# A change to a kernel

A Trainium2 kernel in Tile for eight cores. Each change is traced through the code before it is run; then its result is given, and at the end why.

## The inputs

From the reference program:

~~~python
D_MODEL = 1024
BATCH = 1
SEQ = 256
DEPTH = 1
DEC_BATCH = 1
DEC_SEQ = 1024
PAST_LEN = 128
N_GROUPS = 4
D_POOL = D_MODEL
D_CONV = D_MODEL
D_FNET = D_MODEL
G_POOL = D_POOL // N_GROUPS
G_FNET = D_FNET // N_GROUPS
POOL_WINDOWS = (2, 4, 8, 16)
CONV_WIDTH = 31
CONV_PAD = CONV_WIDTH // 2
D_FF = 4 * D_MODEL
D_PLE = 256
N_BRANCH = 3
D_IN = D_POOL + 2 * D_CONV + D_FNET + N_BRANCH * D_MODEL
SPLITS = (D_POOL, D_POOL + 2 * D_CONV, D_POOL + 2 * D_CONV + D_FNET)
EPS = 1e-6
kernel_name = "hybrid_pool_conv_fourier_encoder"
_first_inputs = setup_float32
_narrow_inputs = setup_float32
~~~

The reference program's inputs, by name, type and shape, before any split over the cores:

~~~text
x_prompt: bfloat16 [1, 256, 1024]
x_sample: bfloat16 [1, 1024, 1024]
p_prompt: bfloat16 [1, 1, 256, 256]
p_sample: bfloat16 [1, 1, 1024, 256]
norm_mix_g: bfloat16 [1, 1024]
w_in: bfloat16 [1, 1024, 7168]
b_gate: bfloat16 [1, 3072]
pool_w: bfloat16 [1, 4, 256, 256]
pool_scale: bfloat16 [1, 1024]
conv_w: bfloat16 [1, 31, 1024]
conv_b: bfloat16 [1, 1024]
conv_ln_g: bfloat16 [1, 1024]
conv_ln_b: bfloat16 [1, 1024]
conv_out_w: bfloat16 [1, 1024, 1024]
fnet_w: bfloat16 [1, 4, 256, 256]
w_o: bfloat16 [1, 1024, 1024]
norm_ff_g: bfloat16 [1, 1024]
w_ff1: bfloat16 [1, 1024, 4096]
w_ff2: bfloat16 [1, 4096, 1024]
norm_ple_g: bfloat16 [1, 1024]
w_ple_gate: bfloat16 [1, 1024, 1024]
w_ple_proj: bfloat16 [1, 256, 1024]
final_norm_g: bfloat16 [1024]
~~~

## The kernel

This version passes the check below.

~~~python
import numpy as np
import ml_dtypes
from concourse import mybir
import concourse.bass as bass
from concourse.libnrt import get_dma_mask_from_physical, PhysicalAddress, logical_to_physical_core_id
BF = mybir.dt.bfloat16
F32 = mybir.dt.float32
ACTF = mybir.ActivationFunctionType
ALU = mybir.AluOpType
A8 = ("core_a", "core_b", "hbm")
GROUPS = [list(range(8))]
EPS = 1e-6
NS, NP = 1024, 256
SPLITS = [(0, 96), (96, 128), (128, 160)]
HALVES = [(0, 96), (96, 160)]
def input_shard_spec():
    return {
        "x_prompt": (None, A8, None),
        "x_sample": (None, A8, None),
        "p_prompt": (None, None, A8, None),
        "p_sample": (None, None, A8, None),
        "conv_w": (None, None, A8),
        "conv_b": (None, A8),
        "fnet_w": (None, ("core_a", "core_b"), None, None),
    }
def _tables():
    bf = ml_dtypes.bfloat16
    ident = np.zeros((128, 160), np.float32)
    ident[np.arange(128), np.arange(128)] = 1.0
    ident[np.arange(128), 128 + np.arange(128) % 32] = 1.0
    c = np.arange(256)
    ang = 2 * np.pi * ((c[:, None] * c[None, :]) % 256) / 256
    chan = np.stack([np.cos(ang), np.sin(ang)], axis=1) / 16.0
    def seq(n):
        half = n // 2
        t = np.arange(half)
        per = []
        for h in range(2):
            k = 2 * np.arange(half) + h
            a = 2 * np.pi * ((t[:, None] * k[None, :]) % n) / n
            per.append(np.stack([np.cos(a), -np.sin(a)], axis=1) / np.sqrt(n))
        return np.stack(per)
    t = np.arange(NS // 2)
    half = np.zeros((2, NS // 2, 2, 257), np.float64)
    for h in range(2):
        k = 2 * (np.arange(257) - h) + h
        a = 2 * np.pi * ((t[:, None] * k[None, :]) % NS) / NS
        half[h, :, 0], half[h, :, 1] = np.cos(a) / np.sqrt(NS), np.sin(a) / np.sqrt(NS)
    half[1, :, :, 0] = 0.0
    core = np.zeros((8, 40), np.float32)
    for p in range(8):
        g, h = p // 2, p % 2
        w = 2 << g
        core[p, 0] = 1.0 / w
        core[p, 1] = 1.0 if h == 0 else -1.0
        t = np.arange(16)
        lo = np.maximum(t - w // 2, 0)
        core[p, 8:16] = (w / (t + w // 2 - 1 - lo + 1))[:8]
        e = np.arange(8)
        hi = np.minimum(e + w // 2 - 1, 7)
        core[p, 16:24] = w / (hi - (e - w // 2) + 1)
    blk = (np.arange(128)[:, None] // 4 == np.arange(32)[None, :]).astype(np.float32)
    return (blk, ident.astype(bf), chan.astype(bf), half.astype(bf), seq(NP).astype(bf), core)
I32 = mybir.dt.int32
ET = mybir.EngineType
def kernel(tc, ins, outs):
    nc = tc.nc
    V, S, T, G = nc.vector, nc.scalar, nc.tensor, nc.gpsimd
    t_blk, t_id, t_chan, t_seq_s, t_seq_p, t_core = _tables()
    c_blk = nc.inline_tensor(t_blk, name="c_blk")
    c_id = nc.inline_tensor(t_id, name="c_ident")
    c_chan = nc.inline_tensor(t_chan, name="c_chan")
    c_ss = nc.inline_tensor(t_seq_s, name="c_seqs")
    c_sp = nc.inline_tensor(t_seq_p, name="c_seqp")
    c_core = nc.inline_tensor(t_core, name="c_core")
    w_in = ins["w_in"][0]
    w_in_k = w_in.rearrange("(k p) n -> p k n", p=128)
    SY = mybir.DependencyInfo(mybir.DependencyClass.Sync, mybir.DependencyReason.DATA)
    issued = []
    DEPTH = 5
    with (
        tc.manual_schedule(engines={ET.PE, ET.Activation, ET.DVE, ET.SP, ET.Pool}),
        tc.sbuf_pool(name="const", bufs=1) as cst,
        tc.sbuf_pool(name="wstream", bufs=10) as wst,
        tc.psum_pool(name="ps", bufs=6) as psp,
        tc.psum_pool(name="pst", bufs=2) as pst,
        tc.sbuf_pool(name="persist", bufs=1) as per,
    ):
        def load(out, src, throttle=False):
            i = nc.sync.dma_start(out=out, in_=src)
            if throttle:
                if len(issued) >= DEPTH:
                    tc.add_manual_dep(i.ins, issued[-DEPTH].ins.name, SY, reason="bounded prefetch")
                issued.append(i)
            return i
        idm = cst.tile([128, 160], BF, name="idm")
        ident = idm[:, 0:128]
        rowsA = cst.tile([40, 128], BF, name="rowsA")
        rowsB = cst.tile([72, 128], BF, name="rowsB")
        corec = cst.tile([128, 40], F32, name="corec")
        warm = cst.tile([128, 2], F32, name="warm")
        epsm = cst.tile([128, 4], F32, name="epsm")
        onesm = cst.tile([128, 128], BF, name="onesm")
        r8 = lambda name: ins[name][0].rearrange("(k p) -> k p", p=128)
        xq = wst.tile([128, 4, 1024], BF, name="wchunk")
        xo_s, xn_s, xo_p, xn_p = xq[:, 0, :], xq[:, 1, :], xq[0:32, 2, :], xq[0:32, 3, :]
        load(xo_s, ins["x_sample"][0])
        blk = cst.tile([128, 32], F32, name="blk")
        early = wst.tile([128, 16, 256], BF, name="wchunk")
        fw, chm = early[:, 0:2, :], early[:, 2:6, :].rearrange("p (k s) n -> p k s n", k=2)
        xp4, junk = early[:, 6, :], early[:, 7, :]
        load(xp4, ins["x_prompt"][0].rearrange("r (c f) -> (r c) f", c=4))
        S.dma_start(out=idm[:], in_=c_id[:])
        load(xo_p, ins["x_prompt"][0])
        S.dma_start(out=rowsA[0:8, :], in_=r8("norm_mix_g"))
        G.dma_start(out=rowsA[8:39, :], in_=ins["conv_w"][0])
        G.dma_start(out=blk[:], in_=c_blk[:])
        G.dma_start(out=rowsA[39:40, :], in_=ins["conv_b"][:])
        G.dma_start(out=fw, in_=ins["fnet_w"][0, 0].rearrange("(k p) n -> p k n", p=128))
        G.dma_start(out=chm, in_=c_chan[:].rearrange("(k p) s n -> p k s n", p=128))
        spid = nc.sync.partition_id()
        wz = cst.tile([128, 512], BF, name="wz")
        V.memset(warm[:], 0.0)
        V.memset(wz[:], 0.0)
        S.activation(warm[:, 1:2], warm[:, 0:1], ACTF.Sigmoid)
        G.memset(epsm[:], -0.5)
        G.memset(onesm[:], 1.0 / 1024)
        identF = cst.tile([128, 128], F32, name="identF")
        onesF = cst.tile([128, 128], F32, name="onesF")
        G.memset(onesF[:], 1.0)
        chunks = {}
        def wload(key, src, pool=None, name="wchunk"):
            t = (pool or wst).tile([128, 8, 512], BF, name=name)
            for h in range(4):
                load(t[:, 2 * h:2 * h + 2, :], src[:, 2 * h:2 * h + 2, :], True)
            chunks[key] = t
        hT = per.tile([128, 8, 160], F32, name="hT")
        xg = per.tile([128, 8, 160], BF, name="xg")
        gates = per.tile([128, 24, 160], BF, name="gates")
        ppj = per.tile([128, 8, 160], BF, name="ppj")
        vA = per.tile([128, 40], F32, name="vA")
        vB = per.tile([128, 72], F32, name="vB")
        pT = per.tile([128, 2, 160], BF, name="pT")
        ppw = per.tile([128, 2, 1024], BF, name="ppw")
        plw = per.tile([128, 4, 2, 256], BF, name="plw")
        poolR = per.tile([128, 8, 160], BF, name="poolR")
        convR = per.tile([128, 8, 160], BF, name="convR")
        fR = per.tile([128, 8, 2, 80], BF, name="fR")
        vg = lambda k: vA[:, k:k + 1]
        vb = lambda i: vB[:, i:i + 1]
        kview = lambda name: ins[name][0].rearrange("(k p) n -> p k n", p=128)
        def gate_tiles(ms):
            for m3 in range(0, len(ms), 3):
                grp3 = ms[m3:m3 + 3]
                ps = psp.tile([128, 3, 160], F32, name="mm")
                for q, m in enumerate(grp3):
                    w = chunks[("g", m // 4)]
                    for k in range(8):
                        T.matmul(ps[:, q, :], lhsT=w[:, k, (m % 4) * 128:(m % 4) * 128 + 128], rhs=xg[:, k, :], start=(k == 0), stop=(k == 7))
                for q, m in enumerate(grp3):
                    S.activation(gates[:, m, :], ps[:, q, :], ACTF.Sigmoid, bias=vb(m))
        with tc.sbuf_pool(name="stage1", bufs=1) as s1:
          with tc.sbuf_pool(name="stage1x", bufs=1) as sx:
            PIECES = [(0, 1), (1, 2), (3, 2), (5, 3)]
            XP = [sx.tile([128, 8, nk, 160], BF, name="xp%d" % i) for i, (k0, nk) in enumerate(PIECES)]
            xf = sx.tile([128, 8, 4, 160], BF, name="xf")
            wfn = sx.tile([128, 8, 256], BF, name="wfn")
            wmix = sx.tile([128, 8, 3, 128], BF, name="wmix")
            xch = tc.collective(replica_groups=GROUPS, shared_outs=[t[:] for t in XP], sems=len(PIECES))
            ccx = xch.__enter__()
            def xcols(k, c0, n):
                i = next(i for i, (k0, nk) in enumerate(PIECES) if k0 <= k < k0 + nk)
                t = XP[i][:, :, k - PIECES[i][0], :]
                if c0 >= 1024:
                    return t[:, :, 128:160]
                return t[:, c0 // 128:(c0 + n) // 128, 0:128]
            tsp = s1.tile([128, 2, 128], BF, name="tsp")
            tss = s1.tile([128, 4, 2, 257], BF, name="tss")
            po_s = s1.tile([128, 256], BF, name="po_s")
            po_p = s1.tile([32, 256], BF, name="po_p")
            def mload(a):
                return load(wmix[:, :, a, :], w_in_k[:, :, bass.ds((1024, 2048, 0)[a] + spid * 128, 128)])
            mload(1)
            mload(0)
            load(corec[:], c_core[bass.ds(spid, 1), :].broadcast_to([128, 40]))
            ss = s1.tile([128, 3], F32, name="ss")
            ms = s1.tile([128, 2], F32, name="ms")
            rs = s1.tile([128, 2], F32, name="rs")
            sig = sx.tile([128, 1280], BF, name="sig")
            vpad = s1.tile([128, 1360], BF, name="vpad")
            upad = s1.tile([128, 1313], BF, name="upad")
            mch = s1.tile([128, 2, 512], BF, name="mch")
            uf = s1.tile([128, 2, 640], BF, name="uf")
            wp = s1.tile([128, 4, 8], BF, name="wp")
            dw = s1.tile([128, 32, 32], BF, name="dw")
            RW = 1328
            rep = [s1.tile([128, RW], BF, name="rep%d" % r) for r in range(4)]
            def stage1(a, c0, n):
                ps = psp.tile([128, 512], F32, name="mm")
                for k in range(8):
                    T.matmul(ps[:, :n], lhsT=wmix[:, k, a, :], rhs=xcols(k, c0, n), start=(k == 0), stop=(k == 7))
                return ps
            def fproj(c0, n):
                for cb in range(2):
                    ps = psp.tile([128, 512], F32, name="mm")
                    for k in range(8):
                        T.matmul(ps[:, :n], lhsT=wfn[:, k, cb * 128:(cb + 1) * 128], rhs=xf[:, k, :, 0:128] if n == 512 else xf[:, k, :, 128:160], start=(k == 0), stop=(k == 7))
                    S.copy(uf[:, cb, c0:c0 + n], ps[:, :n])
            def repc(eng, r, j):
                d, s_ = rep[r][32 * j:32 * j + 32, :], vpad[32 * r:32 * r + 32, 8 * j:8 * j + RW]
                (S.copy if eng is S else eng.tensor_copy)(d, s_)
            wps = psp.tile([128, 512], F32, name="mm")
            def warm_pe(n):
                for _ in range(n):
                    T.matmul(wps[:], lhsT=wz[:, 0:128], rhs=wz[:], start=True, stop=True)
            warm_pe(6)
            V.memset(ss[:], 0.0)
            V.memset(ms[:], 1.0)
            V.memset(wp[:], 0.0)
            S.activation(xn_s[:, 0:640], xo_s[:, 0:640], ACTF.Square, scale=1.0 / 32, accum_out=ss[:, 0:1])
            V.scalar_tensor_tensor(out=xn_s[:, 640:1024], in0=xo_s[:, 640:1024], scalar=1.0 / 1024, in1=xo_s[:, 640:1024], op0=ALU.mult, op1=ALU.mult, accum_out=ss[:, 1:2])
            V.scalar_tensor_tensor(out=junk, in0=xp4, scalar=1.0 / 1024, in1=xp4, op0=ALU.mult, op1=ALU.mult, accum_out=ss[:, 2:3])
            rt_s = psp.tile([128, 8, 128], BF, name="mm")
            rt_p = psp.tile([128, 8, 32], BF, name="mm")
            for k in range(4):
                T.transpose(rt_s[:, k, :], xo_s[:, k * 128:(k + 1) * 128], ident)
            sp_ = pst.tile([128, 1], F32, name="tp")
            T.matmul(sp_[:32, :], lhsT=blk[:], rhs=ss[:, 2:3], start=True, stop=True)
            for k in range(4, 8):
                T.transpose(rt_s[:, k, :], xo_s[:, k * 128:(k + 1) * 128], ident)
            for k in range(8):
                T.transpose(rt_p[:, k, :], xo_p[:, k * 128:(k + 1) * 128], ident[:32, :32])
            vp = pst.tile([128, 128], BF, name="tp")
            T.transpose(vp[:, 0:40], rowsA[:], ident[:40, :40])
            V.tensor_scalar(out=ms[:, 0:1], in0=ss[:, 0:1], scalar1=ss[:, 1:2], scalar2=EPS, op0=ALU.add, op1=ALU.add)
            V.tensor_scalar(out=ms[0:32, 1:2], in0=sp_[:32, :], scalar1=EPS, scalar2=None, op0=ALU.add)
            G.tensor_tensor(out=rs[:], in0=ms[:], in1=epsm[:, 0:2], op=ALU.pow)
            for (t, a, b) in ((vpad, 0, 15), (vpad, 1039, 1054), (vpad, 1310, 1360), (upad, 0, 9), (upad, 1033, 1049), (upad, 1305, 1313)):
                G.memset(t[:, a:b], 0.0)
            S.copy(hT[:, :, 0:128], rt_s[:])
            def chan_mix(cb):
                pm = psp.tile([128, 512], F32, name="mm")
                for s in range(2):
                    for kb in range(2):
                        T.matmul(pm[:, s * 256:(s + 1) * 256], lhsT=chm[:, kb, s, cb * 128:(cb + 1) * 128], rhs=fw[:, kb, :],
                                 start=(kb == 0), stop=(kb == 1))
                return pm
            V.tensor_scalar(out=xn_s, in0=xo_s, scalar1=rs[:, 0:1], scalar2=None, op0=ALU.mult)
            V.tensor_scalar(out=xn_p, in0=xo_p, scalar1=rs[0:32, 1:2], scalar2=None, op0=ALU.mult)
            V.tensor_copy(vA[:], vp[:, 0:40])
            tn_s = [pst.tile([128, 4, 128], BF, name="tp"), psp.tile([128, 4, 128], BF, name="mm")]
            tn_p = pst.tile([128, 8, 32], BF, name="tp")
            for k in range(4):
                T.transpose(tn_s[0][:, k, :], xn_s[:, k * 128:(k + 1) * 128], ident)
            for k in range(8):
                T.transpose(tn_p[:, k, :], xn_p[:, k * 128:(k + 1) * 128], ident[:32, :32])
            for k in range(4, 8):
                T.transpose(tn_s[1][:, k - 4, :], xn_s[:, k * 128:(k + 1) * 128], ident)
            gbc = lambda k0, nk, n: vA[:, k0:k0 + nk].unsqueeze(2).broadcast_to([128, nk, n])
            V.tensor_tensor(out=xg[:, 0:1, 0:128], in0=tn_s[0][:, 0:1, :], in1=gbc(0, 1, 128), op=ALU.mult)
            V.tensor_tensor(out=xg[:, :, 128:160], in0=tn_p[:], in1=gbc(0, 8, 32), op=ALU.mult)
            V.tensor_tensor(out=xg[:, 1:4, 0:128], in0=tn_s[0][:, 1:4, :], in1=gbc(1, 3, 128), op=ALU.mult)
            for k in range(4, 8):
                late = S.activation(xg[:, k, 0:128], tn_s[1][:, k - 4, :], ACTF.Copy, scale=vg(k))
            pm0 = chan_mix(0)
            pm1 = chan_mix(1)
            S.copy(hT[:, :, 128:160], rt_p[:])
            S.copy(mch[:, 0, :], pm0[:])
            S.copy(mch[:, 1, :], pm1[:])
            first = mload(2)
            tc.add_manual_dep(first.ins, late.ins.name, SY, reason="the token exchange goes first")
            load(wfn[:], w_in_k[:, :, bass.ds(3072 + (spid >> 1) * 256, 256)])
            gview = lambda m: w_in_k[:, :, 4096 + m * 512:4096 + (m + 1) * 512]
            rowB = ((0, "b_gate", 24), (24, "pool_scale", 8), (32, "conv_ln_g", 8), (40, "conv_ln_b", 8), (48, "norm_ff_g", 8), (56, "norm_ple_g", 8), (64, "final_norm_g", 8))
            def bload(eng, i):
                r0, name, n = rowB[i]
                src = ins[name][:].rearrange("(k p) -> k p", p=128) if name == "final_norm_g" else r8(name)
                eng.dma_start(out=rowsB[r0:r0 + n, :], in_=src)
            bload(nc.sync, 3)
            wload(("g", 4), gview(4))
            bload(nc.sync, 4)
            bload(nc.sync, 5)
            bload(nc.sync, 6)
            wload(("g", 5), gview(5))
            load(tss[:], c_ss[bass.ds(spid & 1, 1)][0].rearrange("(k p) s n -> p k s n", p=128))
            load(tsp[:], c_sp[bass.ds(spid & 1, 1)][0])
            wload(("g", 0), gview(0))
            load(po_s[:], ins["p_sample"][0, 0])
            load(po_p[:], ins["p_prompt"][0, 0])
            for m in (1, 2, 3):
                wload(("g", m), gview(m))
            load(plw[:], ins["pool_w"][0].rearrange("g (k p) n -> p g k n", p=128))
            load(ppw[:], ins["w_ple_proj"][0].rearrange("(k p) n -> p k n", p=128))
            for m in range(2):
                wload(("co", m), kview("conv_out_w")[:, :, m * 512:(m + 1) * 512])
            for m in range(2):
                wload(("wo", m), kview("w_o")[:, :, m * 512:(m + 1) * 512])
            incs = []
            for i, (k0, nk) in enumerate(PIECES):
                incs.append(ccx.remote_dma_broadcast_einops(XP[i][:].rearrange("p r k t -> p r (k t)"), xg[:, k0:k0 + nk, :].rearrange("p k t -> p (k t)"),
                                                            remote_sem=ccx.sems[i], repeat="R p f -> S p R f"))
            for i in range(len(PIECES)):
                ccx.wait_inc(ccx.sems[i], incs[i], acquire=[XP[i][:]])
            xch.__exit__(None, None, None)
            pid = nc.partition_id()
            grp, par = pid >> 1, pid & 1
            wh = nc.s_assert_within(1 << grp, 1, 8)
            G.tensor_copy(identF[:], ident)
            for i in range(3):
                bload(G, i)
            for r in range(4):
                for j in range(4):
                    nt = min(8, 31 - 8 * j)
                    V.tensor_copy(wp[32 * j:32 * j + 32, r, 0:nt], vA[32 * r:32 * r + 32, 8 + 8 * j:8 + 8 * j + nt])
            V.tensor_tensor(out=dw[:], in0=wp[:].rearrange("p r i -> p (r i)").unsqueeze(2).broadcast_to([128, 32, 32]),
                            in1=idm[:, 128:160].unsqueeze(1).broadcast_to([128, 32, 32]), op=ALU.mult)
            warm_pe(1)
            CH = ((0, 512, 15), (512, 512, 527), (1024, 256, 1054))
            acc = {(a, c0): psp.tile([128, 512], F32, name="mm") for a in (1, 0) for c0, n, o in CH}
            for k in range(8):
                for a in (1, 0):
                    for c0, n, o in CH:
                        T.matmul(acc[a, c0][:, :n], lhsT=wmix[:, k, a, :], rhs=xcols(k, c0, n), start=(k == 0), stop=(k == 7))
            for i, (k0, nk) in enumerate(PIECES):
                for k in range(nk):
                    V.scalar_tensor_tensor(out=xf[:, k0 + k], in0=XP[i][:, 4:8, k, :], scalar=corec[:, 1:2],
                                           in1=XP[i][:, 0:4, k, :], op0=ALU.mult, op1=ALU.add)
            for c0, n, o in CH:
                S.activation(sig[:, c0:c0 + n], acc[1, c0][:, :n], ACTF.Sigmoid)
                V.tensor_tensor(out=vpad[:, o:o + n], in0=acc[0, c0][:, :n], in1=sig[:, c0:c0 + n], op=ALU.mult)
            pu0 = stage1(2, 0, 512)
            S.copy(upad[:, 9:521], pu0[:])
            repc(S, 3, 3)
            pu1 = stage1(2, 512, 512)
            S.copy(upad[:, 521:1033], pu1[:])
            pu2 = stage1(2, 1024, 256)
            S.copy(upad[:, 1049:1305], pu2[:, :256])
            repc(S, 2, 3)
            for r in range(4):
                for j in range(4):
                    if (r, j) not in ((3, 3), (2, 3)):
                        repc(V, r, j)
            vp = pst.tile([128, 128], BF, name="tp")
            T.transpose(vp[:, 0:72], rowsB[:], ident[:72, :72])
            S.copy(vB[:], vp[:, 0:72])
            gate_tiles(list(range(16, 20)))
            fproj(0, 512)
            fproj(512, 128)
          with tc.sbuf_pool(name="stage1y", bufs=1, reuse_waits="tile") as sy:
            csum = sy.tile([128, 1313], F32, name="csum")
            dd = sy.tile([128, 1280], F32, name="dd")
            poolS = sy.tile([128, 8, 160], BF, name="poolS")
            convS = sy.tile([128, 8, 160], BF, name="convS")
            vf = sy.tile([128, 5, 512], BF, name="vf")
            fS = sy.tile([128, 8, 2, 80], BF, name="fS")
            V.tensor_tensor_scan(out=csum[:], data0=upad[:], data1=upad[:], initial=0.0, op0=ALU.add, op1=ALU.bypass)
            for (c0, n, base) in ((0, 1024, 9), (1024, 256, 1049)):
                V.tensor_tensor(out=dd[:, c0:c0 + n], in0=csum[:, bass.ds(wh + (base - 1), n)],
                                in1=csum[:, bass.ds((base - 1) - wh, n)], op=ALU.subtract)
                V.tensor_tensor(out=dd[:, c0:c0 + 8], in0=dd[:, c0:c0 + 8], in1=corec[:, 8:16], op=ALU.mult)
                V.tensor_tensor(out=dd[:, c0 + n - 8:c0 + n], in0=dd[:, c0 + n - 8:c0 + n], in1=corec[:, 16:24], op=ALU.mult)
                td = n // 8
                o0 = 0 if c0 == 0 else 128
                V.scalar_tensor_tensor(out=poolS[:, :, o0:o0 + td], in0=dd[:, c0:c0 + n].rearrange("p (j t) -> p j t", t=td),
                                       scalar=corec[:, 0:1], in1=upad[:, base:base + n].rearrange("p (j t) -> p j t", t=td),
                                       op0=ALU.mult, op1=ALU.subtract)
            with tc.collective(replica_groups=GROUPS, shared_outs=[poolR[:], convR[:], fR[:]], sems=3) as cc:
                def send(i, dst, src):
                    return cc.remote_dma_broadcast_einops(dst, src, remote_sem=cc.sems[i], rearrange="R p S f -> S p R f")
                i0 = send(0, poolR[:], poolS[:])
                for (b0, n) in ((0, 512), (512, 512), (1039, 256)):
                    ps = psp.tile([128, 512], F32, name="mm")
                    for i in range(8):
                        for r in range(4):
                            T.matmul(ps[32 * r:32 * r + 32, :n], lhsT=dw[:, r * 8 + i, :], rhs=rep[r][:, b0 + i:b0 + i + n],
                                     start=(i == 0), stop=(i == 7), tile_position=(0, 32 * r))
                    if n == 512:
                        j0 = b0 // 128
                        S.activation(convS[:, j0:j0 + 4, 0:128], ps[:].rearrange("p (j t) -> p j t", t=128), ACTF.Identity, bias=vA[:, 39:40])
                    else:
                        S.activation(convS[:, :, 128:160], ps[:, :256].rearrange("p (j t) -> p j t", t=32), ACTF.Identity, bias=vA[:, 39:40])
                i1 = send(1, convR[:], convS[:])
                for tb in range(5):
                    ps = psp.tile([128, 512], F32, name="mm")
                    for cb in range(2):
                        T.matmul(ps[:], lhsT=uf[:, cb, tb * 128:(tb + 1) * 128], rhs=mch[:, cb, :], start=(cb == 0), stop=(cb == 1))
                    if tb % 2 == 0:
                        V.tensor_copy(vf[:, tb, :], ps[:])
                    else:
                        S.copy(vf[:, tb, :], ps[:])
                for cb in range(2):
                    pc, pn = [psp.tile([128, 257], F32, name="mm") for _ in range(2)]
                    for s, ps in ((1, pn), (0, pc)):
                        for tb in range(4):
                            T.matmul(ps[:], lhsT=vf[:, tb, s * 256 + cb * 128:s * 256 + cb * 128 + 128], rhs=tss[:, tb, s, :],
                                     start=(tb == 0), stop=(tb == 3))
                    sn = sy.tile([128, 257], F32, name="sn%d" % cb)
                    S.copy(sn[:], pn[:])
                    V.tensor_tensor(out=fS[:, 0:4, cb, 0:64], in0=pc[:, bass.ds(par, 256)].rearrange("p (j t) -> p j t", t=64),
                                    in1=sn[:, bass.ds(par, 256)].rearrange("p (j t) -> p j t", t=64), op=ALU.subtract)
                    V.tensor_tensor(out=fS[:, 4:8, cb, 0:64], in0=pc[:, 1:257][:, ::-1].rearrange("p (j t) -> p j t", t=64),
                                    in1=sn[:, 1:257][:, ::-1].rearrange("p (j t) -> p j t", t=64), op=ALU.add)
                    pq = psp.tile([128, 512], F32, name="mm")
                    for s in range(2):
                        T.matmul(pq[:, :128], lhsT=vf[:, 4, s * 256 + cb * 128:s * 256 + cb * 128 + 128], rhs=tsp[:, s, :],
                                 start=(s == 0), stop=(s == 1))
                    S.copy(fS[:, :, cb, 64:80], pq[:, :128].rearrange("p (j t) -> p j t", t=16))
                fl = "p r c t -> p r (c t)"
                i2 = send(2, fR[:].rearrange(fl), fS[:].rearrange(fl))
                cc.wait_inc(cc.sems[1], i1, acquire=[convR[:]])
                cc.wait_inc(cc.sems[0], i0, acquire=[poolR[:]])
                cc.wait_inc(cc.sems[2], i2, acquire=[fR[:]])
            tp = pst.tile([128, 8, 128], BF, name="tp")
            for k in range(2):
                T.transpose(tp[:, k, :], po_s[:, k * 128:(k + 1) * 128], ident)
                T.transpose(tp[:, 2 + k, :32], po_p[:, k * 128:(k + 1) * 128], ident[:32, :32])
            S.copy(pT[:, :, 0:128], tp[:, 0:2, :])
            S.copy(pT[:, :, 128:160], tp[:, 2:4, :32])
        GM = ((0, 3), (3, 3), (6, 2))
        def rsqrt(pool, x, src, n, tag):
            V.tensor_scalar(out=x, in0=src, scalar1=EPS, scalar2=None, op0=ALU.add)
            y = pool.tile([128, n], F32, name="rq_y" + tag)
            u = pool.tile([128, n], F32, name="rq_u" + tag)
            V.tensor_scalar(out=y[:].bitcast(I32), in0=x.bitcast(I32), scalar1=1, scalar2=None, op0=ALU.logical_shift_right)
            V.tensor_scalar(out=y[:].bitcast(I32), in0=y[:].bitcast(I32), scalar1=-1.0, scalar2=float(0x5F3759DF), op0=ALU.mult, op1=ALU.add)
            for it in range(2):
                V.scalar_tensor_tensor(out=u[:], in0=y[:], scalar=-0.5, in1=y[:], op0=ALU.mult, op1=ALU.mult)
                V.tensor_tensor(out=u[:], in0=u[:], in1=x, op=ALU.mult)
                V.scalar_tensor_tensor(out=x if it == 1 else y[:], in0=u[:], scalar=1.5, in1=y[:], op0=ALU.add, op1=ALU.mult)
        def bc(ap, n, m):
            return ap.unsqueeze(1).broadcast_to([128, m, n])
        with tc.sbuf_pool(name="stage2", bufs=1, reuse_waits="tile") as sb:
          hid = sb.tile([128, 16, 160], BF, name="hid")
          ffS = sb.tile([128, 8, 160], BF, name="ffS")
          ffR = sb.tile([128, 8, 160], BF, name="ffR")
          hgP = sb.tile([128, 8, 160], BF, name="hgP")
          pairx = tc.collective(replica_groups=GROUPS, shared_outs=[hgP[:], ffR[:]], sems=2, alternate_barrier_sems=True)
          ccp = pairx.__enter__()
          ccp.wait_entry_barrier(synchronizes=[hgP[:], ffR[:]])
          def to_partner(i, dst, src):
              for arm in tc.SwitchCoreId([ET.Pool], n=128):
                  me = arm.logical % 8
                  peer = logical_to_physical_core_id(arm.logical - me + (me ^ 1))
                  pa = PhysicalAddress.from_phys(peer)
                  ccp.remote_dma(dst, src, remote_sem=ccp.sems[i], pid=pa.pnc, routing_id=pa.rid,
                                 dma_engine_mask=get_dma_mask_from_physical(arm.pa.phys, peer))
              ccp.wait_inc(ccp.sems[i], 16, acquire=[dst])
          dgf = sb.tile([128, 8, 128], BF, name="dgf")
          with tc.sbuf_pool(name="stage2a", bufs=1, reuse_waits="tile") as s2:
            for m in range(4):
                wload(("f1", m), kview("w_ff1")[:, :, bass.ds((spid & 1) * 2048 + m * 512, 512)])
            w2v = ins["w_ff2"][0].rearrange("(h g k p) n -> h g p k n", h=2, p=128, k=8)
            for half in range(2):
                for kg in range(2):
                    wload(("f2", half, kg), w2v[bass.ds(spid & 1, 1)][0][kg][:, :, half * 512:(half + 1) * 512])
            for m in range(2):
                wload(("pg", m), kview("w_ple_gate")[:, :, m * 512:(m + 1) * 512], sb, "pg%d" % m)
            hg = s2.tile([128, 8, 160], BF, name="hg")
            xc = s2.tile([128, 8, 160], BF, name="xc")
            sq1 = s2.tile([128, 8, 160], BF, name="sq1")
            sl = s2.tile([128, 8, 160], BF, name="sl")
            rr = s2.tile([128, 2], F32, name="rr")
            dS = s2.tile([128, 128], F32, name="dS")
            dP = s2.tile([32, 32], F32, name="dP")
            V.memset(rr[:], 1.0)
            t0 = s2.tile([128, 8, 160], BF, name="t0")
            t1 = s2.tile([128, 8, 160], BF, name="t1")
            t2 = s2.tile([128, 8, 160], BF, name="t2")
            mrg = s2.tile([128, 8, 160], BF, name="mrg")
            sq2 = s2.tile([128, 8, 160], BF, name="sq2")
            gate_tiles([20, 21, 22])
            pm = psp.tile([128, 160], F32, name="mm")
            for k in range(8):
                T.matmul(pm[:], lhsT=onesm[:], rhs=convR[:, k, :], start=(k == 0), stop=(k == 7))
            V.tensor_tensor(out=xc[:], in0=convR[:], in1=bc(pm[:], 160, 8), op=ALU.subtract)
            V.tensor_tensor(out=sq1[:], in0=xc[:], in1=xc[:], op=ALU.mult)
            gate_tiles([23, 0, 1, 2])
            pv = psp.tile([128, 2], F32, name="mm")
            for k in range(8):
                T.matmul(pv[:, 0:1], lhsT=sq1[:, k, 0:128], rhs=onesm[:, 0:1], start=(k == 0), stop=(k == 7))
            for k in range(8):
                T.matmul(pv[0:32, 1:2], lhsT=sq1[:, k, 128:160], rhs=onesm[:, 0:1], start=(k == 0), stop=(k == 7))
            V.tensor_scalar(out=rr[:, 0:1], in0=pv[:, 0:1], scalar1=EPS, scalar2=None, op0=ALU.add)
            V.tensor_scalar(out=rr[0:32, 1:2], in0=pv[0:32, 1:2], scalar1=EPS, scalar2=None, op0=ALU.add)
            G.tensor_tensor(out=rr[:], in0=rr[:], in1=epsm[:, 0:2], op=ALU.pow)
            V.tensor_scalar(out=dS[:], in0=identF[:], scalar1=rr[:, 0:1], scalar2=None, op0=ALU.mult)
            V.tensor_scalar(out=dP[:], in0=identF[0:32, 0:32], scalar1=rr[0:32, 1:2], scalar2=None, op0=ALU.mult)
            gate_tiles([3, 4, 5])
            rp = psp.tile([128, 160], F32, name="mm")
            T.matmul(rp[:, 0:128], lhsT=onesF[:], rhs=dS[:], start=True, stop=True)
            T.matmul(rp[:, 128:160], lhsT=onesF[0:32, :], rhs=dP[:], start=True, stop=True)
            for cb in range(2):
                for h in range(2):
                    fr = fR[:].rearrange("p (g h) c t -> p h c g t", h=2)[:, h, cb]
                    gg = gates[:, 16:24, :].rearrange("p (g c) t -> p c g t", c=2)[:, cb]
                    oo = t1[:].rearrange("p (g c) t -> p c g t", c=2)[:, cb]
                    for (a, b, u, v) in ((0, 128, 0, 64), (128, 160, 64, 80)):
                        G.tensor_tensor(out=oo[:, :, a:b].rearrange("p g (t h) -> p h g t", h=2)[:, h],
                                        in0=gg[:, :, a:b].rearrange("p g (t h) -> p h g t", h=2)[:, h], in1=fr[:, :, u:v], op=ALU.mult)
            for k in range(8):
                G.tensor_scalar(out=dgf[:, k, :], in0=ident, scalar1=vb(64 + k), scalar2=None, op0=ALU.mult)
            gate_tiles(list(range(6, 12)))
            for h in range(2):
                hs = slice(4 * h, 4 * h + 4)
                V.tensor_tensor(out=xc[:, hs, :], in0=xc[:, hs, :], in1=bc(rp[:], 160, 4), op=ALU.mult)
                for k in range(4 * h, 4 * h + 4):
                    V.tensor_scalar(out=xc[:, k, :], in0=xc[:, k, :], scalar1=vb(32 + k), scalar2=vb(40 + k), op0=ALU.mult, op1=ALU.add)
                S.activation(sl[:, hs, :], xc[:, hs, :], ACTF.Sigmoid)
            gate_tiles(list(range(12, 16)))
            for h in range(2):
                V.tensor_tensor(out=sl[:, 4 * h:4 * h + 4, :], in0=sl[:, 4 * h:4 * h + 4, :], in1=xc[:, 4 * h:4 * h + 4, :], op=ALU.mult)
            for (m0, nm) in GM:
                ps = psp.tile([128, 3, 160], F32, name="mm")
                for q in range(nm):
                    m = m0 + q
                    for cb in range(2):
                        T.matmul(ps[:, q, :], lhsT=plw[:, m // 2, cb, (m % 2) * 128:(m % 2) * 128 + 128], rhs=poolR[:, (m // 2) * 2 + cb, :],
                                 start=(cb == 0), stop=(cb == 1))
                for q in range(nm):
                    m = m0 + q
                    V.scalar_tensor_tensor(out=t0[:, m, :], in0=ps[:, q, :], scalar=vb(24 + m), in1=gates[:, m, :], op0=ALU.mult, op1=ALU.mult)
            V.tensor_tensor(out=t0[:], in0=t0[:], in1=t1[:], op=ALU.add)
            def dense(groups, key, rhs, evac):
                m0, nm = groups[0]
                pss = [psp.tile([128, 3, 160], F32, name="mm") for _ in range(nm)]
                def mm(ps, q, m, k):
                    w = chunks[(key, m // 4)]
                    T.matmul(ps[:, q, :], lhsT=w[:, k, (m % 4) * 128:(m % 4) * 128 + 128], rhs=rhs[:, k, :], start=(k == 0), stop=(k == 7))
                for k in range(8):
                    for q in range(nm):
                        mm(pss[q], 0, m0 + q, k)
                for q in range(nm):
                    evac(m0 + q, 1, pss[q])
                for (m0, nm) in groups[1:]:
                    ps = psp.tile([128, 3, 160], F32, name="mm")
                    for q in range(nm):
                        for k in range(8):
                            mm(ps, q, m0 + q, k)
                    evac(m0, nm, ps)
            def ev_co(m0, nm, ps):
                V.tensor_tensor(out=t2[:, m0:m0 + nm, :], in0=ps[:, 0:nm, :], in1=gates[:, 8 + m0:8 + m0 + nm, :], op=ALU.mult)
                V.tensor_tensor(out=mrg[:, m0:m0 + nm, :], in0=t2[:, m0:m0 + nm, :], in1=t0[:, m0:m0 + nm, :], op=ALU.add)
            dense(GM, "co", sl, ev_co)
            for (m0, nm) in GM:
                ps = psp.tile([128, 3, 160], F32, name="mm")
                for q in range(nm):
                    for k in range(2):
                        T.matmul(ps[:, q, :], lhsT=ppw[:, k, (m0 + q) * 128:(m0 + q + 1) * 128], rhs=pT[:, k, :], start=(k == 0), stop=(k == 1))
                S.copy(ppj[:, m0:m0 + nm, :], ps[:, 0:nm, :])
            def ev_wo(m0, nm, ps):
                V.tensor_tensor(out=hT[:, m0:m0 + nm, :], in0=ps[:, 0:nm, :], in1=hT[:, m0:m0 + nm, :], op=ALU.add)
                for m in range(m0, m0 + nm):
                    V.tensor_scalar(out=hg[:, m, :], in0=hT[:, m, :], scalar1=vb(48 + m), scalar2=None, op0=ALU.mult)
                S.activation(sq2[:, m0:m0 + nm, :], hT[:, m0:m0 + nm, :], ACTF.Square)
            dense(GM, "wo", mrg, ev_wo)
            pr = pst.tile([128, 160], F32, name="tp")
            r2 = sb.tile([128, 160], F32, name="r2")
            to_partner(0, hgP[:], hg[:])
            def ev_f1(dst, own):
                def ev(m0, nm, ps):
                    rl = sb.tile([128, 3, 160], BF, name="rl%d" % (m0 % 2))
                    S.activation(rl[:, 0:nm, :], ps[:, 0:nm, :], ACTF.Relu)
                    if own and m0 == 0:
                        for m in range(8):
                            T.matmul(pr[:], lhsT=onesm[:], rhs=sq2[:, m, :], start=(m == 0), stop=(m == 7))
                        V.tensor_scalar(out=r2[:], in0=pr[:], scalar1=EPS, scalar2=None, op0=ALU.add)
                        V.reciprocal(r2[:], r2[:])
                    o = dst[:, m0:m0 + nm, :]
                    if own:
                        V.tensor_tensor(out=o, in0=rl[:, 0:nm, :], in1=bc(r2[:], 160, nm), op=ALU.mult)
                    V.tensor_tensor(out=o, in0=o if own else rl[:, 0:nm, :], in1=rl[:, 0:nm, :], op=ALU.mult)
                return ev
            G16 = [(m0, min(3, 16 - m0)) for m0 in range(0, 16, 3)]
            dense(G16, "f1", hg, ev_f1(hid, True))
            for half in range(2):
                w = chunks[("pg", half)]
                for k in range(8):
                    V.tensor_scalar(out=w[:, k, :], in0=w[:, k, :], scalar1=vb(56 + k), scalar2=None, op0=ALU.mult)
            hidP = s2.tile([128, 16, 160], BF, name="hidP")
            dense(G16, "f1", hgP, ev_f1(hidP, False))
            def f2w(m, k):
                return chunks[("f2", m // 4, k // 8)][:, k % 8, (m % 4) * 128:(m % 4) * 128 + 128]
            pss = [psp.tile([128, 160], F32, name="mm") for _ in range(3)]
            for k in range(16):
                for m in range(3):
                    T.matmul(pss[m][:], lhsT=f2w(m, k), rhs=hidP[:, k, :], start=(k == 0), stop=(k == 15))
            for m in range(3):
                S.copy(ffS[:, m, :], pss[m][:])
            for (m0, nm) in GM[1:]:
                ps = psp.tile([128, 3, 160], F32, name="mm")
                for q in range(nm):
                    for k in range(16):
                        T.matmul(ps[:, q, :], lhsT=f2w(m0 + q, k), rhs=hidP[:, k, :], start=(k == 0), stop=(k == 15))
                S.copy(ffS[:, m0:m0 + nm, :], ps[:, 0:nm, :])
            to_partner(1, ffR[:], ffS[:])
            pairx.__exit__(None, None, None)
          with tc.sbuf_pool(name="stage2b", bufs=1, reuse_waits="tile") as s3:
            osv = outs[1][0].rearrange("(r q) d -> q r d", q=128)
            opv = outs[0][0].rearrange("(r q) d -> q r d", q=32)
            pf = s3.tile([128, 8, 160], F32, name="pf")
            oaA = s3.tile([128, 8, 1024], BF, name="oaA")
            oaB = s3.tile([32, 8, 1024], BF, name="oaB")
            land = [oaA[:], oaB[:]]
            hv, st_ = [], []
            for hi, (c0, c1) in enumerate(HALVES):
                n = c1 - c0
                d = dict(n=n, c0=c0, c1=c1)
                for nm_ in ("hb", "sq"):
                    d[nm_] = s3.tile([128, 8, n], BF, name="%s_%d" % (nm_, hi))
                d["r3s"] = s3.tile([128, n], F32, name="r3s_%d" % hi)
                d["dg"] = s3.tile([n, n], F32, name="dg_%d" % hi)
                d["rf"] = s3.tile([128, 1], F32, name="rf_%d" % hi)
                hv.append(d)
            for si, (c0, c1) in enumerate(SPLITS):
                n = c1 - c0
                d = dict(n=n, c0=c0, c1=c1)
                d["g"] = g_ = hv[0 if si == 0 else 1]
                o = c0 - g_["c0"]
                d["hb"], d["r3s"] = g_["hb"][:, :, o:o + n], (g_["r3s"], o)
                for nm_, dt_ in (("sq3", BF), ("h3", BF), ("pgb", BF)):
                    d[nm_] = s3.tile([128, 8, n], dt_, name="%s_%d" % (nm_, si))
                d["pg"] = pf[:, :, c0:c1]
                d["rg"] = s3.tile([128, 1], F32, name="rg_%d" % si)
                d["ob"] = s3.tile([128, 256] if si else [n, 1024], BF, name="ob_%d" % si)
                st_.append(d)
            def ff2_mm(hi, half, qs=(0, 1, 2, 3)):
                d = hv[hi]
                n, c0, c1 = d["n"], d["c0"], d["c1"]
                if qs[0] == 0:
                    d["ps", half] = psp.tile([128, 4, n], F32, name="mm")
                ps = d["ps", half]
                for q in qs:
                    for k in range(16):
                        T.matmul(ps[:, q, :], lhsT=f2w(4 * half + q, k), rhs=hid[:, k, c0:c1], start=(k == 0), stop=(k == 15))
            def partner_share(hi):
                c0, c1 = HALVES[hi]
                n = c1 - c0
                E = V if hi == 0 else G
                for ms in (slice(0, 4), slice(4, 8)):
                    E.tensor_tensor(out=pf[:, ms, c0:c1], in0=ffR[:, ms, c0:c1], in1=bc(r2[:, c0:c1], n, 4), op=ALU.mult)
                    E.tensor_tensor(out=hT[:, ms, c0:c1], in0=pf[:, ms, c0:c1], in1=hT[:, ms, c0:c1], op=ALU.add)
            def ff2_ev(hi, half):
                d = hv[hi]
                c0, c1 = d["c0"], d["c1"]
                ms = slice(half * 4, half * 4 + 4)
                V.tensor_tensor(out=d["hb"][:, ms, :], in0=d["ps", half][:], in1=hT[:, ms, c0:c1], op=ALU.add)
                S.activation(d["sq"][:, ms, :], d["hb"][:, ms, :], ACTF.Square)
            def ff2(hi, half):
                ff2_mm(hi, half)
                ff2_ev(hi, half)
            def norm3(hi):
                d = hv[hi]
                n, rf = d["n"], d["rf"]
                st = pst.tile([128, 1], F32, name="tp")
                for m in range(8):
                    T.matmul(st[:n, :], lhsT=d["sq"][:, m, :], rhs=onesm[:, 0:1], start=(m == 0), stop=(m == 7))
                V.tensor_scalar(out=rf[:n, :], in0=st[:n, :], scalar1=EPS, scalar2=None, op0=ALU.add)
                G.tensor_tensor(out=rf[:n, :], in0=rf[:n, :], in1=epsm[:n, 0:1], op=ALU.pow)
            def diag3(hi):
                d = hv[hi]
                n = d["n"]
                V.tensor_scalar(out=d["dg"][:], in0=identF[:n, :n], scalar1=d["rf"][:n, :], scalar2=None, op0=ALU.mult)
            def spread3(hi):
                d = hv[hi]
                n = d["n"]
                r3 = pst.tile([128, n], F32, name="tp")
                T.matmul(r3[:], lhsT=onesF[:n, :], rhs=d["dg"][:], start=True, stop=True)
                V.tensor_copy(d["r3s"][:], r3[:])
            def ple(si, half):
                d = st_[si]
                ps = psp.tile([128, 4, d["n"]], F32, name="mm")
                w = chunks[("pg", half)]
                for q in range(4):
                    for k in range(8):
                        T.matmul(ps[:, q, :], lhsT=w[:, k, q * 128:(q + 1) * 128], rhs=d["hb"][:, k, :], start=(k == 0), stop=(k == 7))
                d["pps", half] = ps
            def ple_sig(si, half):
                d = st_[si]
                ms = slice(half * 4, half * 4 + 4)
                pg = d["pg"]
                r3, o = d["r3s"]
                V.tensor_tensor(out=pg[:, ms, :], in0=d["pps", half][:], in1=bc(r3[:, o:o + d["n"]], d["n"], 4), op=ALU.mult)
                S.activation(d["pgb"][:, ms, :], pg[:, ms, :], ACTF.Sigmoid)
            def ple_add(si, half):
                d = st_[si]
                c0, c1 = d["c0"], d["c1"]
                ms = slice(half * 4, half * 4 + 4)
                pg = d["pgb"]
                V.tensor_tensor(out=pg[:, ms, :], in0=pg[:, ms, :], in1=ppj[:, ms, c0:c1], op=ALU.mult)
                V.tensor_tensor(out=d["h3"][:, ms, :], in0=pg[:, ms, :], in1=d["hb"][:, ms, :], op=ALU.add)
            def ple_sq(si, half, E):
                d = st_[si]
                ms = slice(half * 4, half * 4 + 4)
                if E is S:
                    S.activation(d["sq3"][:, ms, :], d["h3"][:, ms, :], ACTF.Square)
                else:
                    E.tensor_tensor(out=d["sq3"][:, ms, :], in0=d["h3"][:, ms, :], in1=d["h3"][:, ms, :], op=ALU.mult)
            def fin_mm(si):
                d = st_[si]
                n = d["n"]
                nq = 4 if si else 1
                np_ = n * nq
                st = pst.tile([128, 1], F32, name="tp")
                tp = lambda r: dict(tile_position=(0, n * r)) if nq > 1 else {}
                d["otp"] = [psp.tile([128, 4 // nq, 128], F32, name="mm") for _ in range(2)]
                for m in range(8):
                    r = m // 2 if nq > 1 else 0
                    o = d["otp"][m % 2][n * r:n * r + n, 0, :] if nq > 1 else d["otp"][m // 4][:n, m % 4, :]
                    T.matmul(o, lhsT=d["h3"][:, m, :], rhs=dgf[:, m, :], start=True, stop=True, **tp(r))
                for m in range(8):
                    for r in range(nq):
                        T.matmul(st[n * r:n * r + n, :], lhsT=d["sq3"][:, m, :], rhs=onesm[:, 0:1], start=(m == 0), stop=(m == 7), **tp(r))
                rg = d["rg"]
                V.tensor_scalar(out=rg[:np_, :], in0=st[:np_, :], scalar1=EPS, scalar2=None, op0=ALU.add)
                G.tensor_tensor(out=rg[:np_, :], in0=rg[:np_, :], in1=epsm[:np_, 0:1], op=ALU.pow)
            def fin_out(si):
                d = st_[si]
                n, ob, rg = d["n"], d["ob"], d["rg"]
                if si:
                    S.activation(ob[:, 0:128], d["otp"][0][:, 0, :], ACTF.Copy, scale=rg[:])
                    V.tensor_scalar(out=ob[:, 128:256], in0=d["otp"][1][:, 0, :], scalar1=rg[:], scalar2=None, op0=ALU.mult)
                    return
                p0, p1 = [t[:n].rearrange("p k f -> p (k f)") for t in d["otp"]]
                S.activation(ob[:, 0:512], p0, ACTF.Copy, scale=rg[:n, :])
                V.tensor_scalar(out=ob[:, 512:1024], in0=p1, scalar1=rg[:n, :], scalar2=None, op0=ALU.mult)
            with tc.collective(replica_groups=GROUPS, shared_outs=land, sems=4) as cc:
                cc.wait_entry_barrier(synchronizes=land)
                def mask_to_root(phys, root):
                    return 0xFFFF if phys == root else get_dma_mask_from_physical(phys, root)
                XF = [(0, oaA[0:48]), (0, oaA[48:96]), (1, oaA[96:128]), (2, oaB[:])]
                def gather(si):
                    ob = st_[si]["ob"]
                    for arm in tc.SwitchCoreId([ET.Pool], n=128):
                        me = arm.logical % 8
                        root = logical_to_physical_core_id(arm.logical - me)
                        pa = PhysicalAddress.from_phys(root)
                        def send(x, dst, src):
                            cc.remote_dma(dst, src, remote_sem=cc.sems[x], pid=pa.pnc, routing_id=pa.rid,
                                          dma_engine_mask=mask_to_root(arm.pa.phys, root))
                        if me != 0 and si == 0:
                            for x in range(2):
                                send(x, XF[x][1][:, me, :], ob[48 * x:48 * x + 48, :])
                        elif me != 0:
                            sem = cc.sems[si + 1].sem
                            cc.remote_dma_fused([bass.RemoteDMATransfer(
                                dma_engine_mask=mask_to_root(arm.pa.phys, root),
                                pieces=[([bass.Src(ob[32 * c:32 * c + 32, :])],
                                         [bass.Dst(XF[si + 1][1][:, me, c * 256:c * 256 + 256], rid=pa.rid, pnc=pa.pnc, write_sem=sem)])
                                        for c in range(4)])])
                def arrive(x):
                    si, dst = XF[x]
                    for arm in tc.SwitchCoreId([ET.Pool], n=128):
                        me = arm.logical % 8
                        if me == 0:
                            root = logical_to_physical_core_id(arm.logical)
                            tot = sum(bin(mask_to_root(logical_to_physical_core_id(arm.logical + r), root)).count("1") for r in range(1, 8))
                            cc.wait_inc(cc.sems[x], tot, acquire=[dst])
                def rows(si):
                    return opv if si == 2 else osv[SPLITS[si][0]:SPLITS[si][1]]
                def write_own(si):
                    with tc.If(pid == 0):
                        ob = st_[si]["ob"]
                        if si:
                            S.dma_start(out=rows(si)[:, 0, :].rearrange("q (c f) -> c q f", c=4), in_=ob[:])
                        else:
                            nc.sync.dma_start(out=rows(0)[:, 0, :], in_=ob[:])
                def write(x):
                    si, src = XF[x]
                    r0 = 48 if x == 1 else 0
                    with tc.If(pid == 0):
                        nc.sync.dma_start(out=rows(si)[r0:r0 + src.shape[0], 1:8, :], in_=src[:, 1:8, :])
                for hi in range(2):
                    partner_share(hi)
                ff2(0, 0)
                ff2(0, 1)
                ff2(1, 0)
                norm3(0)
                diag3(0)
                ple(0, 0)
                spread3(0)
                ple(0, 1)
                ple_sig(0, 0)
                ple_sig(0, 1)
                ff2_mm(1, 1)
                ple_add(0, 0)
                ple_add(0, 1)
                ple_sq(0, 0, S)
                ple_sq(0, 1, S)
                ff2_ev(1, 1)
                fin_mm(0)
                norm3(1)
                fin_out(0)
                diag3(1)
                ple(1, 0)
                ple(1, 1)
                spread3(1)
                gather(0)
                write_own(0)
                ple_sig(1, 0)
                ple_sig(1, 1)
                ple(2, 0)
                ple(2, 1)
                ple_add(1, 0)
                ple_add(1, 1)
                ple_sq(1, 0, S)
                ple_sq(1, 1, S)
                ple_sig(2, 0)
                ple_sig(2, 1)
                fin_mm(1)
                ple_add(2, 0)
                ple_add(2, 1)
                ple_sq(2, 0, V)
                ple_sq(2, 1, V)
                arrive(0)
                write(0)
                arrive(1)
                write(1)
                fin_out(1)
                gather(1)
                write_own(1)
                fin_mm(2)
                fin_out(2)
                gather(2)
                arrive(2)
                write(2)
                write_own(2)
                arrive(3)
                write(3)
~~~

## The check

Each version is built for the chip and then run in the instruction-level simulator with its race detector on. The run must end, and the outputs must be finite and agree with the reference within bounds. A version can fail by a data race, a semaphore race, a deadlock, NaN or inf, wrong values, a read of memory that it has not written, or a refusal by the build. The simulator fills memory that was never written with NaN and refuses most reads of bytes that still belong to an earlier tile. Tile gives a tile its slot at its first write; tiles of one tag take their slots in the order in which the code first writes them, while other ready work may be reordered; a deadlock over slots is found when the kernel is built.

## Change 1, to the kernel above

~~~diff
--- before.py
+++ after.py
@@ -711,8 +711,7 @@
                     for r in range(nq):
                         T.matmul(st[n * r:n * r + n, :], lhsT=d["sq3"][:, m, :], rhs=onesm[:, 0:1], start=(m == 0), stop=(m == 7), **tp(r))
                 rg = d["rg"]
-                V.tensor_scalar(out=rg[:np_, :], in0=st[:np_, :], scalar1=EPS, scalar2=None, op0=ALU.add)
-                G.tensor_tensor(out=rg[:np_, :], in0=rg[:np_, :], in1=epsm[:np_, 0:1], op=ALU.pow)
+                G.tensor_scalar(out=rg[:np_, :], in0=st[:np_, :], scalar1=EPS, scalar2=-0.5, op0=ALU.add, op1=ALU.pow)
             def fin_out(si):
                 d = st_[si]
                 n, ob, rg = d["n"], d["ob"], d["rg"]
~~~

### Trace

1. The diff has one hunk, inside `fin_mm`. Two instructions, a `V.tensor_scalar` (add EPS, from `st` into `rg`) and a `G.tensor_tensor` (pow of `rg` with `epsm`), become one `G.tensor_scalar` with `in0=st[:np_, :]`, `scalar1=EPS`, `scalar2=-0.5`, `op0=ALU.add`, `op1=ALU.pow`, output `rg[:np_, :]`. Touched are the tile `st` (pool `pst`, tag "tp", [128, 1] F32), the tile `rg` (pool `s3`, [128, 1] F32) and, by removal, a read of `epsm`. No semaphore, tag or shape changes.

2. Where does `st` live? In `fin_mm`: `st = pst.tile([128, 1], F32, name="tp")`. The pool is opened by `tc.psum_pool(name="pst", bufs=2) as pst`, so `st` occupies a PSUM bank. It is written by `T.matmul(st[n * r:n * r + n, :], ...)`, which agrees, since TensorE can write only PSUM. The `st` in `fin_mm` is local; the similarly named `st_` is a list of dicts and is not the operand.

3. Which engine reads it now? `V, S, T, G = nc.vector, nc.scalar, nc.tensor, nc.gpsimd`, so `G` is GpSimd explicitly, not an engine-agnostic handle that could be rerouted. The pools are under `tc.manual_schedule(engines={... ET.DVE, ET.SP, ET.Pool})`, and the call names its engine. The new instruction is thus a Pool instruction with a PSUM input operand.

4. Is that legal? The Trainium skill's PSUM page says GpSimd has neither read nor write access to PSUM, and that any GpSimd op with a PSUM operand fails the compiler back end's verifier. The removed `V.tensor_scalar` was the step that carried the statistic from PSUM to SBUF, after which `G.tensor_tensor` read `rg[:np_, :]`, an SBUF tile. With it gone, the Pool engine is asked to read the bank itself.

5. Do other Pool compute lines in the kernel read PSUM, which would contradict step 4? `G.tensor_tensor(out=rs[:], in0=ms[:], in1=epsm[:, 0:2], op=ALU.pow)` reads `ms` from `s1` and `epsm` from `cst`, both SBUF. `G.tensor_copy(identF[:], ident)` reads `idm` in `cst`. The `t1` products read `gates`, `fR`. `dgf` reads `ident` with the scalar `vb(64 + k)`, a column of `vB` in `per`. `partner_share(1)` on G reads `ffR`, `r2`, `pf`, `hT`, all SBUF. In `norm3` the PSUM tile `st` goes first through `V.tensor_scalar(out=rf[:n, :], in0=st[:n, :], ...)`, and G takes over only on `rf`. The kernel everywhere evacuates PSUM with V or S first.

6. How often is the instruction built? `fin_mm(0)`: n = 96, nq = 1, np_ = 96. `fin_mm(1)` and `fin_mm(2)`: n = 32, nq = 4, np_ = 128. Each of the three calls emits the instruction unconditionally, outside any `tc.If` or `SwitchCoreId` arm. The first, at `fin_mm(0)`, already carries the PSUM operand, on every core.

7. Would the value be right if it were admitted? `st` holds mean(h3²), because `onesm` is 1/1024; then (x + 1e-6)^-0.5 matches the old result, with `epsm` set by `G.memset(epsm[:], -0.5)`. Rows 0..np_-1 are all written by the matmuls: 96 rows for si = 0, and 4 × 32 rows for si = 1, 2. The arithmetic gives no wrong value and no unwritten read.

8. Does ordering change? The release of the "tp" slot now depends on a Pool read rather than a DVE read. Three uses of "tp" run in the neighbourhood: `fin_mm(0)`, `norm3(1)` and `spread3(1)`, with two slots. The third, `r3` in `spread3(1)`, reuses the slot of `fin_mm(0)`'s `st`, whose Pool reader precedes `norm3(1)`'s Pool pow and waits only for TensorE. No cycle arises. Dependencies through `rg` to `fin_out` remain tracked: the S and V readers follow the G writer as before.

9. Weighing: values, coverage and slot order all hold, but the Pool read of a PSUM tile has no port behind it, and it appears in each of three unconditional calls. Such an operand is a static property of the instruction, so it is met while building, before any simulated cycle. The forecast is a refusal by the build at the `G.tensor_scalar` of `fin_mm(0)`.

Verdict before the run: the build refuses it (chance of passing: 3 in 100).

### Result

The version was refused by the build.

~~~text
AssertionError: tensor_scalar on nc.gpsimd: op0=add and op1=pow must each be one of bypass, add, subtract, mult, max, min, is_equal, is_gt, is_ge, is_le, is_lt, the Pool engine's TENSOR_SCALAR op set (neuron-cc: NCC_IXCG966 "Instruction engine check failed (Pool)"; a bit-vector op pair is a Vector-engine-only form there, NCC_IBIR766). not_equal and the bit-vector ops run on nc.vector.tensor_scalar; divide, pow, mod and abs_max on neither engine's tensor_scalar
~~~

## Why change 1 failed

Another version passed the same check. Against the failing version (the hunks that bear on the fault; 2 others are left out):

~~~diff
--- before.py
+++ after.py
@@ -711,7 +711,8 @@
                     for r in range(nq):
                         T.matmul(st[n * r:n * r + n, :], lhsT=d["sq3"][:, m, :], rhs=onesm[:, 0:1], start=(m == 0), stop=(m == 7), **tp(r))
                 rg = d["rg"]
-                G.tensor_scalar(out=rg[:np_, :], in0=st[:np_, :], scalar1=EPS, scalar2=-0.5, op0=ALU.add, op1=ALU.pow)
+                V.tensor_scalar(out=rg[:np_, :], in0=st[:np_, :], scalar1=EPS, scalar2=None, op0=ALU.add)
+                G.tensor_tensor(out=rg[:np_, :], in0=rg[:np_, :], in1=epsm[:np_, 0:1], op=ALU.pow)
             def fin_out(si):
                 d = st_[si]
                 n, ob, rg = d["n"], d["ob"], d["rg"]
~~~

The refused line is `G.tensor_scalar(out=rg[:np_, :], in0=st[:np_, :], scalar1=EPS, scalar2=-0.5, op0=ALU.add, op1=ALU.pow)`. The message checks the op pair: each of `op0` and `op1` of a `tensor_scalar` on `nc.gpsimd` must be in a fixed list, which holds `add` but not `pow`. It adds that `pow` runs on neither engine's `tensor_scalar`. The assertion is met when the first such call is traced, in `fin_mm(0)`. This rule comes from the message; the skill pages give no such op list.

The same line breaks a second rule, from the PSUM skill page: GpSimd cannot read PSUM, and `st` comes from `psum_pool(name="pst")`. The message does not mention that operand, so whether it would have been refused separately is not run.

Hunk 1 of the repair restores two instructions. `V.tensor_scalar` adds EPS with `scalar2=None`, reading PSUM on VectorE; `G.tensor_tensor(..., in1=epsm[:np_, 0:1], op=ALU.pow)` takes the power from SBUF, a form that the passing kernel already uses in `norm3`. That removes both illegal features, so it cures the fault.

On a chip. The build refuses this version, so no program exists and nothing reaches a chip.

The trace in hindsight. The refusal and its instruction were foreseen, but by a different rule: step 4 decided on the PSUM operand, while the message objects to the op pair with `op1=pow`. Step 4's rule stands on the PSUM page, yet the result does not test it, since the build stopped at the ops. Step 5 listed `tensor_tensor` with `ALU.pow` on G, but no step asked whether `pow` is allowed in a Pool `tensor_scalar`. Step 7 took up the two ops only for their value, not their legality. Step 8, on slot order, stays not run for this version. Step 9 places the refusal "at the `G.tensor_scalar` of `fin_mm(0)`", which fits the message.

To carry over. When two instructions are fused or moved to another engine, check every op of the new form against that engine's list for that instruction, as well as the memory of each operand: `pow` accepted in a Pool `tensor_tensor` says nothing of `tensor_scalar`.
